# A change to a kernel

A Trainium2 kernel in raw Bass. Each change is traced through the code before it is run; then its result is given, and at the end why.

## The inputs

From the reference program:

~~~python
D_MODEL = 1024
BATCH = 1
SEQ = 1024
DEPTH = 1
PLE_DIM = 256
EPS = 1e-6
GLA_HEADS = 4
GLA_DK = 64
GLA_DV = 128
GLA_RANK = 16
GLA_TAU = 16.0
GLA_CHUNK = 64
GLA_WIDTH = GLA_HEADS * GLA_DV
NSA_HEADS = 8
NSA_KV_HEADS = 2
NSA_GROUP = NSA_HEADS // NSA_KV_HEADS
NSA_DH = 64
NSA_WIDTH = NSA_HEADS * NSA_DH
NSA_KVW = NSA_KV_HEADS * NSA_DH
CMP_LEN = 32
CMP_STRIDE = 16
CMP_HIDDEN = 2 * NSA_DH
SLC_BLOCK = 64
SLC_TOPN = 16
WINDOW = 512
Q_BLOCK = 128
N_BRANCH = 3
ROPE_THETA = 500000.0
ROPE_DIM = NSA_DH // 4
MIX_WIDTH = GLA_WIDTH + NSA_WIDTH
SPLIT_SIZES = [
    GLA_HEADS * GLA_DK,
    GLA_HEADS * GLA_DK,
    GLA_WIDTH,
    GLA_RANK,
    GLA_WIDTH,
    NSA_WIDTH,
    NSA_KVW, NSA_KVW,
    NSA_KVW, NSA_KVW,
    NSA_KVW, NSA_KVW,
    NSA_HEADS * N_BRANCH,
    NSA_WIDTH,
]
IN_WIDTH = int(sum(SPLIT_SIZES))
SPLIT_POINTS = [int(v) for v in np.cumsum(SPLIT_SIZES)[:-1]]
kernel_name = "hymba_gla_nsa_sandwich_ple"
_drawn_inputs = setup_inputs
def setup_inputs(seed: int = 0) -> dict:
    key = jax.random.key(seed)
    ks = jax.random.split(key, 24)
    f32 = jnp.float32
    def nrm(k, shape, scale):
        return jax.random.normal(k, shape, f32) * scale
    def gain(k, shape):
        return 1.0 + 0.01 * jax.random.normal(k, shape, f32)
    L = DEPTH
    return {
        "x": nrm(ks[0], (BATCH, SEQ, D_MODEL), 1.0),
        "p": nrm(ks[1], (DEPTH, BATCH, SEQ, PLE_DIM), 1.0),
        "pre_norm": gain(ks[2], (L, D_MODEL)),
        "w_in": nrm(ks[3], (L, D_MODEL, IN_WIDTH), D_MODEL ** -0.5),
        "gla_a_up": nrm(ks[4], (L, GLA_RANK, GLA_HEADS * GLA_DK), GLA_RANK ** -0.5),
        "gla_a_bias": nrm(ks[5], (L, GLA_HEADS * GLA_DK), 0.1),
        "gla_out_norm": gain(ks[6], (L, GLA_DV)),
        "cmp_pos_k": nrm(ks[7], (L, CMP_LEN, NSA_DH), 0.02),
        "cmp_w1_k": nrm(ks[8], (L, CMP_LEN * NSA_DH, CMP_HIDDEN), (CMP_LEN * NSA_DH) ** -0.5),
        "cmp_w2_k": nrm(ks[9], (L, CMP_HIDDEN, NSA_DH), CMP_HIDDEN ** -0.5),
        "cmp_pos_v": nrm(ks[10], (L, CMP_LEN, NSA_DH), 0.02),
        "cmp_w1_v": nrm(ks[11], (L, CMP_LEN * NSA_DH, CMP_HIDDEN), (CMP_LEN * NSA_DH) ** -0.5),
        "cmp_w2_v": nrm(ks[12], (L, CMP_HIDDEN, NSA_DH), CMP_HIDDEN ** -0.5),
        "w_out": nrm(ks[13], (L, MIX_WIDTH, D_MODEL), MIX_WIDTH ** -0.5),
        "post_norm": gain(ks[14], (L, D_MODEL)),
        "ple_proj": nrm(ks[15], (L, PLE_DIM, D_MODEL), PLE_DIM ** -0.5),
        "ple_gate": nrm(ks[16], (L, D_MODEL, D_MODEL), D_MODEL ** -0.5),
        "ple_norm": gain(ks[17], (L, D_MODEL)),
    }
def setup_inputs(seed=0):
    import zlib
    import numpy as np
    out = dict(_drawn_inputs(seed))
    spreads = {}
    factors = {'pre_norm': 4.432,
     'gla_out_norm': 46.924,
     'cmp_pos_k': 90.107,
     'cmp_pos_v': 157.159,
     'post_norm': 124.55,
     'ple_norm': 200.0,
     'gla_a_bias': 2.776}
    for name, (base, spread) in spreads.items():
        noise = np.random.default_rng([zlib.crc32(name.encode()), seed]).standard_normal(out[name].shape)
        drawn = base * np.exp(spread * noise) if base else spread * noise
        out[name] = __import__('jax').numpy.asarray(drawn.astype(out[name].dtype))
    for name, factor in factors.items():
        out[name] = (out[name] * factor).astype(out[name].dtype)
    return out
~~~

## The kernel

This version passes the check below. Parts that the changes do not touch are left out, as marked.

~~~python
from contextlib import ExitStack
import numpy as np
import concourse.bass as bass
from concourse import mybir
F32 = mybir.dt.float32
F32R = mybir.dt.float32r
BF16 = mybir.dt.bfloat16
U16 = mybir.dt.uint16
U32 = mybir.dt.uint32
ALU = mybir.AluOpType
ACT = mybir.ActivationFunctionType
P = 128
SEQ, DM = 1024, 1024
NT = SEQ // P
KD = DM // P
EPS = 1e-6
GH, GDK, GDV, RANK = 4, 64, 128, 16
NH, NKV, DH = 8, 2, 64
GRP = NH // NKV
CLEN, CSTR = 32, 16
NCMP = (SEQ - CLEN) // CSTR + 1
# ... lines 22 to 35 left out
def shape_constants():
# ... lines 37 to 53 left out
    low = 0xF14A
    m = np.zeros((P, M_END), np.uint16)
    m[:, SEQ - P:SEQ] = np.where(k <= q, 0, low)
    m[:, M_WIN:M_WIN + P] = np.where(k > q, 0, low)
    m[:, M_WIN + (WT - 1) * P:M_WIN + WT * P] = np.where(k <= q, 0, low)
    i = np.arange(M_END - M_CMP)[None, :] - 7 * 8
    m[:, M_CMP:] = np.where(i * CSTR + CLEN - 1 <= q, 0, low)
# ... lines 61 to 65 left out
def chunk_plan():
    return [("gqk", True, KD, 8, 512), ("gv", False, KD, 8, 512), ("kv3", False, KD, 8, 512),
            ("nq", False, KD, 8, 512), ("ag", True, KD, 6, 304), ("gz", False, KD, 8, 512),
# ... lines 69 to 72 left out
def build_program(nc, a):
    chunks = chunk_plan()
    cidx = {c[0]: i for i, c in enumerate(chunks)}
# ... lines 76 to 81 stand in the diff
    def region(kb):
        at = used[0]
        used[0] += int(kb * 1024)
        return at
    def sb(name, shape, dt, at):
        return nc.alloc_sbuf_tensor_at(name, shape, dt, offset=at)
    R1 = region(64)
    R2 = region(18)
    R3 = region(32)
    R4 = region(22)
    R5 = region(16)
# ... lines 93 to 97 left out
    raw = sb("w_raw", [P, RAW, 512], F32, R2)
    Wh = sb("w_hi", [P, SPLIT, 512], F32R, R2 + 6144)
    Wl = sb("w_lo", [P, SPLIT, 512], F32R, R2 + 12288)
    GQK = sb("gla_qkT", [P, 4, SEQ], F32, R3)
    GV = sb("gla_v", [P, NT, 512], F32, R3 + 16384)
    KSW = sb("rot_keys", [P, NT, 4, DH], F32, R4)
# ... lines 104 to 110 stand in the diff
    NZ = sb("nsa_zT", [P, 4, SEQ], F32, R6 + 16384)
    W1 = sb("cmp_w1", [P, 2, 16, P], F32, R7)
    GZ = sb("gla_z", [P, NT, 512], F32, R7)
    small = [R8]
    def sm(name, shape, dt=F32, size=4):
        n = size
        for s in shape[1:]:
            n *= s
        at = small[0]
        small[0] += (n + 31) // 32 * 32
        assert small[0] <= R8 + int(7.9 * 1024)
        return sb(name, shape, dt, at)
    CT = sm("consts", [P, C_END])
    gpre = sm("pre_gain", [P, KD])
# ... lines 125 to 131 stand in the diff
    RG = sm("gate_over_sum", [P, 4 * 48])
    ident = CT[:, C_ID:C_ID + P]
    W2 = sm("cmp_w2", [P, 2, DH])
    PB = sm("cmp_pos", [P, 2, 16])
# ... lines 136 to 150 left out
    QP = [sb(f"gla_q_pairs{i}", [P, 2, NT, 2, P // 2], F32, at) for i, at in enumerate((R2 + 10240, R1 + 16384))]
    GM = sb("gla_masks", [P, len(LEVELS), P], F32, R2)
    DG = sb("gla_diag", [P, NT, GH], F32, R2 + 9728)
    GS = sb("gla_state", [P, 2, 2, P], F32, R2 + 4608)
    GBL = sb("gla_decay_last", [P, 2, NT], F32, R2 + 6656)
    GSS = sb("gla_ss", [P, 3, NT * GH], F32, R2 + 6784)
    GSQ = sb("gla_sq", [P, GH, P], F32, R2 + 10240)
    QS = sb("qT_hi_lo", [P, NH, SEQ], F32R, R1)
    K1 = sb("kT_hi_hi", [P, 4, SEQ], F32R, R1 + 32768)
    K2 = sb("kT_lo_lo", [P, 4, SEQ], F32R, R1 + 49152)
# ... lines 161 to 168 stand in the diff
    OB = sb("o_low_half", [64, 512], F32, R6 + 4096)
    OT = sb("o_sum", [P, 2, P], F32, R6 + 6144)
    MGh = sb("mix_glaT_hi", [P, 4, SEQ], F32R, R1)
# ... lines 172 to 182 left out
    SQ = sb("squares", [P, 2, DM], F32, R5 + 8192)
    PR = sb("p_tok", [P, NT, PLE], F32, R5)
# ... lines 185 to 187 left out
    def bank(i):
        return PSUM[:, i, :]
    def sem(name):
        return ctx.enter_context(nc.semaphore(name))
# ... lines 192 to 202 left out
    s_wlo = sem("w_lo_made")
    s_wused = sem("w_used")
    s_bank = sem("bank_done")
# ... lines 206 to 212 stand in the diff
    s_cmp = sem("cmp_hidden")
    s_csig = sem("cmp_sigmoid")
    s_ch = sem("cmp_silu")
# ... lines 216 to 223 stand in the diff
    s_h = sem("x_again_in")
    s_pin = sem("p_in")
    s_gn = sem("gains_in")
# ... lines 227 to 230 left out
    s_z = sem("gla_z_made")
# ... lines 232 to 258 left out
    s_exp = sem("probs")
    s_rg = sem("gate_over_sum")
    s_norm = sem("probs_scaled")
# ... lines 262 to 269 stand in the diff
    s_nend = sem("nsa_tile_end")
    s_mtr = sem("mix_turned")
    s_mhi = sem("mixT_hi")
# ... lines 273 to 290 left out
    def reader(c, b):
        name = chunks[c][0]
        if name in plain:
            return "A" if b % 2 == 0 else "D"
        if name == "ag":
            return "A" if b in (0, 1, 2, 4) else "D"
        return "A" if name in ("pgA", "pgB") else "D"
    order = [(c, b) for c in range(len(chunks)) for b in range(chunks[c][3])]
    read_count = {}
    n_read = {"A": 0, "D": 0}
# ... lines 301 to 304 left out
    def wait_read(eng, c, b):
        eng.wait_ge(s_eva if reader(c, b) == "A" else s_evd, read_count[c, b])
    def wait_chunk_read(eng, c):
        last = {reader(c, b): b for b in range(chunks[c][3])}
        for b in last.values():
            wait_read(eng, c, b)
# ... lines 311 to 313 left out
    def place(c, b):
        col, t = divmod(b, 4)
        return t + 4 * (chunks[c][0][2] == "B"), slice(512 * col, 512 * col + 512)
    used_count = []
    for c, k in piece:
        used_count.append((used_count[-1] if used_count else 0) + (k < final_piece(c)))
    def wait_used(eng, i):
        c, k = piece[i]
        if k < final_piece(c):
            eng.wait_ge(s_wused, used_count[i])
        elif k == chunks[c][2] - 1:
            eng.wait_ge(s_bank, bank0[c + 1])
        else:
            eng.wait_ge(s_bank, bank0[c] + 4)
    def raw_count(i):
        return sum(16 * (3 if chunks[piece[j][0]][0] == "ag" else 1) for j in range(i % RAW, i + 1, RAW))
    def halves(ap, z, first):
        v = ap.rearrange("p c (n z) -> p (c n) z", z=z)
        return v[:, :, 0:z // 2] if first else v[:, :, z // 2:z]
    def decay_queries(eng, lev, par):
        z, r = LEVELS[lev], slice(64 * par, 64 * par + 64)
# ... lines 335 to 337 left out
        return eng.tensor_tensor(out, second(XB[r, lev % 2]), second(GQK[r, 0:2]), ALU.mult)
    qorder = [t for i in reversed(range(NT // 2)) for t in (NT - 1 - i, i)]
    TRING, ORING = 2, 2
    steps = [(kv, qt, br) for kv in range(NKV) for qt in qorder for br in range(3)]
    def span(qt, br):
        if br == 0:
            return 0, NCMP
        n = qt + 1 if br == 1 else min(qt + 1, WT)
        return (qt + 1 - n) * P, n * P
    units = []
    first_unit = []
    for s, (kv, qt, br) in enumerate(steps):
        first_unit.append(len(units))
# ... lines 351 to 356 stand in the diff
        ops, after = {}, {}
        for s, step in enumerate(steps):
            nk = span(*step[1:])[1]
            for g in range(GRP):
                n = GRP * s + g
                ops["score", n] = "P", 0.83 * nk + 60, s
                after["score", n] = [("mask_max", n - 2)]
                ops["mask_max", n] = "V", 1.04 * nk + 120, s
                after["mask_max", n] = [("score", n), ("turn", first_unit[s - 5] - 1 if s >= 6 else -1)]
                ops["exponent", n] = "A", 0.83 * nk + 250, s
                after["exponent", n] = [("mask_max", n)]
                e = scaler[step[2]][g]
                ops["scale" + e, n] = e if e != "P" else "G", {"V": 0.6, "A": 0.83, "P": 3.6}[e] * nk + 150, s
                after["scale" + e, n] = [("gate", s)]
            ops["gate", s] = "V", 250, s
            after["gate", s] = [("exponent", GRP * s + GRP - 1)]
# ... lines 373 to 392 stand in the diff
        while len(line) < len(ops):
            best = None
            for rank, kind in enumerate(kinds):
                if not queue[kind]:
                    continue
                op = kind, queue[kind][0]
                deps = [d for d in after[op] if d in ops]
                if any(d not in end for d in deps):
                    continue
                eng, dur, s = ops[op]
                start = max([free[eng]] + [end[d] + 200 for d in deps])
# ... lines 404 to 407 left out
            eng, dur, _ = ops[op]
            free[eng] = end[op] = start + dur
            queue[op[0]].pop(0)
            line.append(op)
        return line
    timeline = attention_timeline()
    scaled = {"V": s_normd, "A": s_norma, "P": s_norm}
    stacks = [("k", h, half) for h in range(4) for half in range(2)] + [("c", 0, 0)] \
        + [("q", h, half) for h in range(4) for half in range(2)]
    def probs(s):
        kv, qt, br = steps[s]
        return (PCM, PSL, PWN)[br][:, (s // 3) % 2]
    def spread(copy, b):
        n, half = divmod(b - 2, 2)
        ps, t0 = bank(b), half * 512
        for kv in range(NKV):
            src = ps[64 * kv:64 * kv + 64]
            copy(DC[0:64, n, kv, t0:t0 + 512], src)
            ins = copy(DC[64:128, n, kv, t0:t0 + 511], src[:, 1:512]) if t0 == 0 else \
                copy(DC[64:128, n, kv, t0 - 1:t0 + 511], src)
# ... lines 428 to 430 left out
    def _(sp):
# ... lines 432 to 436 left out
        def load_piece(i):
# ... lines 438 to 442 left out
            if name in wide:
                k, half = divmod(k, 2)
# ... lines 445 to 476 left out
        sp.wait_ge(s_pv, len(units))
# ... lines 478 to 492 left out
    def _(pe):
        pe.wait_ge(s_const, 32)
        for half in range(2):
            pe.wait_ge(s_xn, 4 * half + 4)
# ... lines 497 to 504 left out
        def project(name, tokens, ready=None):
            c = cidx[name]
            _, moving, kt, banks, _ = chunks[c]
            cuts = [(0, 48), (48, 176), (176, 304)] if name == "ag" else \
                [(m * P, (m + 1) * P) for m in range(4)]
            for k in range(kt):
                i = piece0[c] + k
                pe.wait_ge(s_wlo, i + 1)
                wh, wl = Wh[:, i % SPLIT], Wl[:, i % SPLIT]
                kk, col = divmod(k, 2) if name in wide else (k, 0)
                first, final = kk == 0, k >= final_piece(c)
                xh, xl = tokens(kk)
                for b in range(4 * col, 4 * col + 4) if name in wide else range(banks):
                    if first and ready:
                        ready(b)
                    elif first and c > 0 and b < chunks[c - 1][3]:
                        wait_read(pe, c - 1, b)
                    if moving:
                        lo, hi = cuts[b // 2]
                        ts = slice(b % 2 * 512, b % 2 * 512 + 512)
                        ops = ((wh[:, lo:hi], xh[:, ts]), (wh[:, lo:hi], xl[:, ts]), (wl[:, lo:hi], xh[:, ts]))
                        out = bank(b)[0:hi - lo, :]
                    else:
                        t = place(c, b)[0] if name in wide else b
                        ts = slice(t * P, t * P + P)
                        ops = ((xh[:, ts], wh), (xh[:, ts], wl), (xl[:, ts], wh))
                        out = bank(b)
                    for n, (lhs, rhs) in enumerate(ops):
                        mm = pe.matmul(out, lhs, rhs, start=(first and n == 0), stop=(final and n == 2))
                    if final:
                        mm.then_inc(s_bank, 1)
                if not final:
                    mm.then_inc(s_wused, 1)
        def xt(k):
            return XTh[:, k], XTl[:, k]
        def first_xt(k):
            pe.wait_ge(s_xlo, KD + k + 1)
            return xt(k)
        project("gqk", first_xt, lambda b: pe.wait_ge(s_xlo, KD + b + 1))
        for name in ("gv", "kv3", "nq", "ag"):
            project(name, xt)
# ... lines 546 to 562 left out
        for ct in range(2):
            for half in range(2):
                pe.matmul(bank(ct * 2 + half), GAU[32:32 + RANK, ct * P:(ct + 1) * P],
                          AG[32:32 + RANK, half * 512:half * 512 + 512],
# ... lines 567 to 570 left out
        mm.then_inc(s_cht, 1)
        pe.wait_ge(s_chc, 1)
        for n in range(2):
            for kv in range(NKV):
# ... lines 575 to 581 stand in the diff
        for t in range(NT):
            for ct in range(2):
                mm = pe.matmul(bank(7)[:, t * GH + 2 * ct:t * GH + 2 * ct + 2],
                               ATT[:].rearrange("p t h q -> p (t h q)")[:, ct * SEQ + t * P:ct * SEQ + (t + 1) * P],
# ... lines 586 to 630 left out
        for u in range(len(stacks)):
            kind, h, half = stacks[u]
# ... lines 633 to 636 left out
            for i in range(4):
                t = 4 * half + i
                if kind == "q":
                    mm = pe.transpose(bank(u % 8)[:, i * P:(i + 1) * P],
                                      NQ[:, t, 2 * h:2 * h + 2].rearrange("p h d -> p (h d)"), ident)
                elif kind == "k":
                    for r in (slice(0, 64), slice(64, 128)):
                        mm = pe.matmul(bank(u % 8)[r, i * P:(i + 1) * P], KSW[:, t, h], ident,
                                       start=True, stop=True)
            if kind == "c":
                for kv in range(NKV):
                    for r in (slice(0, 64), slice(64, 128)):
                        mm = pe.matmul(bank(u % 8)[r, kv * 64:kv * 64 + NCMP], KCN[0:NCMP, kv],
                                       ident[0:NCMP, 0:NCMP], start=True, stop=True)
            mm.then_inc(s_qtr, 1)
        pe.wait_ge(s_qlo, len(stacks))
        def scores(n):
            s, g = divmod(n, GRP)
            kv, qt, br = steps[s]
            k0, nk = span(qt, br)
            if n >= 2:
                pe.wait_ge(s_ttr, n - 1)
            lhs = QS[:, kv * GRP + g, qt * P:(qt + 1) * P]
            for c0 in range(0, nk, 512):
                w = min(512, nk - c0) if br else NCMP + 1
                out = bank(n % 2 * 2 + c0 // 512)[:, 0:w]
                if br == 0:
                    kk = [KC1[:, kv], KC2[:, kv]]
                else:
                    ks = slice(k0 + c0, k0 + c0 + w)
                    kk = [K1[:, (br - 1) * NKV + kv, ks], K2[:, (br - 1) * NKV + kv, ks]]
# ... lines 668 to 670 left out
        def turn(u):
            s, i = units[u]
            kv, qt, br = steps[s]
            if i == 0:
# ... lines 675 to 699 stand in the diff
            elif kind == "turn":
                turn(n)
            elif kind == "values":
                values(n)
        pe.wait_ge(s_ttr, GRP * len(steps))
        for u in range(8):
            if u == 6:
                pe.wait_ge(s_oev, 2 * NT)
# ... lines 708 to 717 left out
        project("woA", mixed, lambda b: pe.wait_ge(s_mlo, b + 1))
# ... lines 719 to 725 left out
        project("woB", mixed, lambda b: pe.wait_ge(s_pplo, b - 3) if b >= 4 else wait_read(pe, cidx["woA"], b))
# ... lines 727 to 742 left out
        project("pgA", turned_h(0), lambda b: pe.wait_ge(s_hlo, b + 1))
        turn_h(1)
        project("ppA", turned_p, lambda b: pe.wait_ge(s_hlo, KD + b + 1))
# ... lines 746 to 748 left out
    def _(act):
        chain = [0]
        def link(ins):
            chain[0] += 1
            ins.then_inc(s_a, 1)
            act.wait_ge(s_a, chain[0])
        act.wait_ge(s_const, 32)
        for t in SUM_ACT:
            act.wait_ge(s_x[t], 16)
            link(act.activation(GQK[:, 0], XN[:, t], ACT.Square, accum_out=st[:, 0, t:t + 1]))
        def split_hi(i):
# ... lines 760 to 764 left out
            act.activation(Wh[:, i % SPLIT, 0:w], raw[:, i % RAW, 0:w], ACT.Copy).then_inc(s_whi, 1)
        for u in range(2 * KD):
            half, k = divmod(u, KD)
# ... lines 768 to 771 left out
            act.activation(XTh[:, k, half * 512:half * 512 + 512], bank(u % 8), ACT.Copy,
                           scale=gpre[:, k:k + 1]).then_inc(s_xhi, 1)
        def read_out(c):
            name = chunks[c][0]
            for b in range(chunks[c][3]):
                ps, done = bank(b), bank0[c] + b + 1
                mine = reader(c, b) == "A"
                out = None
                if name in plain and mine:
                    act.wait_ge(s_bank, done)
                    scale = 1.0
                    if name == "gqk":
                        out = GQK[:, b // 2, b % 2 * 512:b % 2 * 512 + 512]
                        scale = GDK ** -0.5 if b < 4 else 1.0
                    elif name == "gv":
                        out = GV[:, b]
                    elif name == "nq":
                        out = NQ[:, b].rearrange("p h d -> p (h d)")
                    else:
                        t, cols = place(c, b)
                        out = MIX[:, t, cols]
                    act.activation(out, ps, ACT.Copy, scale=scale).then_inc(s_eva, 1)
# ... lines 794 to 801 stand in the diff
                    if b < 2:
                        cols = slice(b * 512, b * 512 + 512)
                        act.activation(AG[0:24, cols], ps[0:24], ACT.Sigmoid)
                        act.activation(AG[32:48, cols], ps[32:48], ACT.Copy).then_inc(s_eva, 1)
                    else:
                        spread(lambda o, i_: act.activation(o, i_, ACT.Copy), b).then_inc(s_eva, 1)
                elif name in ("gz", "nz"):
# ... lines 809 to 811 left out
                    elif name == "nz":
                        wait_read(act, cidx["gz"], 6 + b)
                    act.activation(SG[:, b % 2], ps, ACT.Sigmoid).then_inc(s_sig, 1)
                elif name in ("pgA", "pgB"):
# ... lines 816 to 818 left out
        def softplus(n):
            if n == 0:
                act.wait_ge(s_z, 4)
# ... lines 822 to 824 left out
            if n == 1:
                act.activation(GLS[:], GLS[:], ACT.Exp, scale=-1.0).then_inc(s_soft, 1)
            else:
                act.activation(GLS[:], GLS[:], ACT.Ln, bias=1.0).then_inc(s_sp, 1)
        def chunk_work(c, start):
            for k in range(start, chunks[c][2]):
# ... lines 831 to 833 left out
                if chunks[c][0] == "gz" and k in (2, 3, 4):
                    softplus(k - 2)
        for c in range(cidx["woA"]):
            chunk_work(c, 2 if c == 0 else 0)
            if chunks[c][0] == "ag":
                read_out(c)
                act.wait_ge(s_cmp, 1)
                for n in range(2):
# ... lines 842 to 848 stand in the diff
            act.activation(QTI[:], GB[:], ACT.Exp, scale=1.0 / 16).then_inc(s_dec_t, 1)
            act.activation(GBL[:], GB[:].rearrange("p c (t j) -> p c t j", j=P)[:, :, :, P - 1], ACT.Exp,
                           scale=1.0 / 16)
            act.wait_ge(s_ddk, 1)
            act.activation(KTI[:], KTI[:], ACT.Exp, scale=1.0 / 16).then_inc(s_dec_t, 1)
        for lev, z in enumerate(LEVELS):
            x = XB[:, lev % 2]
            act.wait_ge(s_dec_d, lev + 1)
            act.activation(halves(x, z, True), halves(x, z, True), ACT.Exp, scale=-1.0 / 16)
            act.activation(halves(x, z, False), halves(x, z, False), ACT.Exp, scale=1.0 / 16).then_inc(s_dec_e, 1)
            if lev == 1:
                decays_to_ends()
        for w in range(4):
            act.wait_ge(s_kt, w + 1)
            act.activation(KTN[:, 2 * w:2 * w + 2].rearrange("p t c -> p (t c)"), bank(w),
                           ACT.Copy).then_inc(s_ktn, 1)
        for t in range(NT):
            act.wait_ge(s_o, t + 1)
            b = 4 + 2 * (t % 2)
            link(act.activation(OG[:, t].rearrange("p (c r d) -> p r c d", c=2, r=2),
                                PSUM[:, b:b + 2, 0:256].rearrange("p r (c d) -> p r c d", c=2), ACT.Copy))
# ... lines 870 to 873 left out
        for u, (kind, h, half) in enumerate(stacks):
            act.wait_ge(s_qtr, u + 1)
            cols, ps = slice(half * 512, half * 512 + 512), bank(u % 8)
            if kind == "q":
                for par in range(2):
                    ins = act.activation(QS[0:64, 2 * h + par, cols], ps[64 * par:64 * par + 64], ACT.Copy)
            elif kind == "k":
                ins = act.activation(K1[:, h, cols], ps, ACT.Copy)
            else:
                ins = act.activation(KC1[:, :, 0:NCMP], ps[:, 0:P].rearrange("p (c j) -> p c j", c=2)[:, :, 0:NCMP],
                                     ACT.Copy)
            ins.then_inc(s_qhi, 1)
        def exponent(n):
            s, g = divmod(n, GRP)
            kv, qt, br = steps[s]
            nk = span(qt, br)[1]
# ... lines 890 to 902 stand in the diff
                act.wait_ge(s_oev, j)
            act.activation(OB[:], bank(6 + j % ORING)[64:128], ACT.Copy).then_inc(s_ob, 1)
        def scale_act(n):
            s, g = divmod(n, GRP)
            nk = span(*steps[s][1:])[1]
# ... lines 908 to 920 stand in the diff
            act.wait_ge(s_mtr, u + 1)
            act.activation(MGh[:, u // 2, u % 2 * 512:u % 2 * 512 + 512], bank(u), ACT.Copy).then_inc(s_mhi, 1)
            if u in (3, 5):
# ... lines 924 to 933 left out
        def turn_p():
            for u in range(4):
                act.wait_ge(s_ptr, u + 1)
                act.activation(pTh[:, u // 2, u % 2 * 512:u % 2 * 512 + 512], bank(4 + u),
                               ACT.Copy).then_inc(s_pphi, 1)
# ... lines 939 to 942 left out
        def turn_h(group):
            for k in range(KD):
                act.wait_ge(s_htr, KD * group + k + 1)
                act.activation(HTh[:, k, 512 * group:512 * group + 512], bank(k), ACT.Copy).then_inc(s_hhi, 1)
# ... lines 947 to 950 left out
        def split_nsa():
            act.wait_ge(s_nend, 2 * NT)
            for m in range(4):
                act.activation(MNh[:, m], NZ[:, m], ACT.Copy).then_inc(s_nhi, 1)
# ... lines 955 to 962 left out
    def _(pool):
# ... lines 964 to 971 left out
        for group in range(2):
            ts = slice(4 * group, 4 * group + 4)
            pool.wait_ge(s_a, sum(t < ts.stop for t in SUM_ACT))
            pool.wait_ge(s_ssq_d, sum(t < ts.stop for t in SUM_DVE))
            inverse_rms(st[:, 1, ts], st[:, 2, ts], st[:, 0, ts], DM, 4, s_rms)
        def split_lo(i):
# ... lines 978 to 980 left out
            pool.tensor_tensor(Wl[:, i % SPLIT, 0:w], raw[:, i % RAW, 0:w],
                               Wh[:, i % SPLIT, 0:w].bitcast(F32), ALU.subtract).then_inc(s_wlo, 1)
# ... lines 983 to 985 left out
        for t in range(NT):
            wait_read(pool, cidx["gz"], t)
# ... lines 988 to 1006 left out
        for t in range(NT):
            pool.wait_ge(s_og, t + 1)
            ts = slice(GH * t, GH * t + GH)
            inverse_rms(GSS[:, 1, ts], GSS[:, 2, ts], GSS[:, 0, ts], GDV, GH, s_orms)
        for n in [n for kind, n in timeline if kind == "scaleP"]:
            s, g = divmod(n, GRP)
            nk = span(*steps[s][1:])[1]
# ... lines 1014 to 1016 left out
        for i in range(piece0[cidx["woA"]], len(piece)):
            split_lo(i)
            for name, stats, total, n, done in (("woB", st, s_hss, 4, s_hr), ("pgA", st, s_hss, 8, s_hr),
                                                ("pgB", st2, s_ess, 4, s_er)):
                if i == piece0[cidx[name]] + 5:
                    pool.wait_ge(total, n)
                    ts = slice(n - 4, n)
                    inverse_rms(stats[:, 1, ts], stats[:, 2, ts], stats[:, 0, ts], DM, 4, done)
        for t in range(4, NT):
            pool.wait_ge(s_ess, t + 1)
            ts = slice(t, t + 1)
            inverse_rms(st2[:, 1, ts], st2[:, 2, ts], st2[:, 0, ts], DM, 1, s_er)
    @block.vector
    def _(dve):
        chain = [0]
        def link(ins):
            chain[0] += 1
            ins.then_inc(s_d, 1)
            dve.wait_ge(s_d, chain[0])
# ... lines 1036 to 1041 left out
            dve.tensor_tensor_reduce(GV[:, 0:2].rearrange("p a b -> p (a b)"), XN[:, t], XN[:, t], 1.0, 0.0,
                                     ALU.mult, ALU.add, st[:, 0, t:t + 1]).then_inc(s_ssq_d, 1)
        def scale_x(group):
            dve.wait_ge(s_rms, group + 1)
# ... lines 1046 to 1051 stand in the diff
        sum_squares(2)
        for u in range(2 * KD):
            half, k = divmod(u, KD)
            if u == 2:
                scale_x(1)
            cols = slice(half * 512, half * 512 + 512)
            dve.wait_ge(s_xhi, u + 1)
            dve.scalar_tensor_tensor(XTl[:, k, cols], bank(u % 8), gpre[:, k:k + 1],
                                     XTh[:, k, cols].bitcast(F32), ALU.mult, ALU.subtract).then_inc(s_xlo, 1)
        def read_out(c):
            name = chunks[c][0]
            for b in range(chunks[c][3]):
# ... lines 1064 to 1067 left out
                if name in plain:
                    dve.wait_ge(s_bank, done)
                    if name == "gqk":
                        out = GQK[:, b // 2, b % 2 * 512:b % 2 * 512 + 512]
                        if b < 4:
                            dve.tensor_scalar(out, ps, GDK ** -0.5, None, ALU.mult).then_inc(s_evd, 1)
                            continue
                    elif name == "gv":
                        out = GV[:, b]
                    elif name == "nq":
                        out = NQ[:, b].rearrange("p h d -> p (h d)")
                    else:
                        t, cols = place(c, b)
                        out = MIX[:, t, cols]
                    dve.tensor_copy(out, ps).then_inc(s_evd, 1)
# ... lines 1083 to 1090 stand in the diff
                elif name in ("gz", "nz"):
                    dve.wait_ge(s_sig, b + 1 + (8 if name == "nz" else 0))
                    out = GZ[:, b] if name == "gz" else NZ[:, b // 2, b % 2 * 512:b % 2 * 512 + 512]
                    dve.tensor_tensor(out, ps, SG[:, b % 2], ALU.mult).then_inc(s_evd, 1)
                elif name in ("ppA", "ppB"):
# ... lines 1096 to 1098 left out
                    dve.tensor_tensor(g, ps, g, ALU.mult).then_inc(s_evd, 1)
        def rotate(x, cos, sin, n):
# ... lines 1101 to 1112 left out
            link(dve.tensor_tensor(t2, x2, sin, ALU.mult))
            dve.tensor_tensor(x1, x1, cos, ALU.mult)
            link(dve.tensor_tensor(x2, x2, cos, ALU.mult))
            dve.tensor_tensor(x1, x1, t2, ALU.subtract)
            link(dve.tensor_tensor(x2, x2, t1, ALU.add))
        def raise_rank(ct):
            for half in range(2):
                dve.wait_ge(s_la, 2 * ct + half + 1)
                dve.tensor_scalar(GLZ[:, ct, half * 512:half * 512 + 512], bank(2 * ct + half),
                                  GBI[:, ct:ct + 1], None, ALU.add).then_inc(s_z, 1)
# ... lines 1123 to 1127 left out
        for c in range(cidx["woA"]):
            read_out(c)
            name = chunks[c][0]
            if name == "kv3":
                rotate(KSW[:], *tables(4), P)
            elif name == "nq":
                wait_chunk_read(dve, c)
                rotate(NQ[:], *tables(NH), P)
            elif name == "ag":
# ... lines 1137 to 1141 left out
                link(dve.tensor_copy(GT[:].rearrange("p t h b -> p (t h b)"), bank(5)[:, 0:NT * 24]))
# ... lines 1143 to 1145 left out
                dve.wait_ge(s_cht, 1)
                for n in range(2):
                    ins = dve.tensor_copy(HCT[:, n, 0:CROWS], bank(6 + n)[:, 0:CROWS])
# ... lines 1149 to 1158 stand in the diff
                dve.wait_ge(s_sp, 1)
                link(dve.scalar_tensor_tensor(GLZ[:], GLZ[:], 0.0, GLS[:], ALU.min, ALU.subtract))
                one = CT[:, C_ONE:C_ONE + 1].to_broadcast([P, P])
                for ct in range(2):
                    for t in range(NT):
                        ts = slice(t * P, (t + 1) * P)
# ... lines 1165 to 1169 left out
        def level_diff(lev):
# ... lines 1171 to 1174 left out
            dve.tensor_tensor(XB[:, lev % 2].rearrange("p c (n z) -> p (c n) z", z=z), b2,
                              b2[:, :, z // 2 - 1:z // 2].to_broadcast([P, 2 * SEQ // z, z]),
                              ALU.subtract).then_inc(s_dec_d, 1)
# ... lines 1178 to 1184 left out
        dve.tensor_tensor(KTI[:].rearrange("p c (t j) -> p (c t) j", j=P),
                          b3[:, :, P - 1:P].to_broadcast([P, 2 * NT, P]), b3, ALU.subtract).then_inc(s_ddk, 1)
# ... lines 1187 to 1191 left out
        link(dve.tensor_copy(DG[:].rearrange("p t h -> p (t h)"), bank(7)[:, 0:NT * GH]))
        for t in range(NT):
            ins = dve.tensor_tensor(ATT[:, t], ident.unsqueeze(1).to_broadcast([P, GH, P]),
# ... lines 1195 to 1214 left out
        def scale_output(t):
            dve.wait_ge(s_orms, t + 1)
            dve.wait_ge(s_gain, t + 1)
            for h in range(GH):
                hs = slice(h * P, (h + 1) * P)
                i = t * GH + h
                ins = dve.scalar_tensor_tensor(GZ[:, t, hs], OG[:, t, hs], GSS[:, 2, i:i + 1], GZ[:, t, hs],
                                               ALU.mult, ALU.mult)
            ins.then_inc(s_gend, 1)
        for t in range(NT - 1):
# ... lines 1225 to 1228 left out
            for ct in range(2):
                for par in range(2):
                    r = slice(64 * par, 64 * par + 64)
# ... lines 1232 to 1234 left out
                    else:
                        ins = dve.scalar_tensor_tensor(new, GS[r, t % 2, ct], GBL[r, ct, t:t + 1], add,
                                                       ALU.mult, ALU.add)
            ins.then_inc(s_st, 1)
            if t >= 1:
                scale_output(t - 1)
        scale_output(NT - 2)
# ... lines 1242 to 1247 stand in the diff
            if kind == "q":
                for par in range(2):
                    ins = dve.tensor_tensor(QS[64:128, 2 * h + par, cols], ps[64 * par:64 * par + 64],
                                            QS[0:64, 2 * h + par, cols].bitcast(F32), ALU.subtract)
            elif kind == "k":
                ins = dve.tensor_tensor(K2[:, h, cols], ps, K1[:, h, cols].bitcast(F32), ALU.subtract)
            else:
                ins = dve.tensor_tensor(KC2[:, :, 0:NCMP],
                                        ps[:, 0:P].rearrange("p (c j) -> p c j", c=2)[:, :, 0:NCMP],
                                        KC1[:, :, 0:NCMP].bitcast(F32), ALU.subtract)
            ins.then_inc(s_qlo, 1)
        dve.wait_ge(s_mk, 16)
        def mask_max(n):
            s, g = divmod(n, GRP)
            kv, qt, br = steps[s]
            nk = span(qt, br)[1]
            m0 = {0: M_CMP + 7 * 8 - 8 * qt, 1: SEQ - nk, 2: M_WIN + WT * P - nk}[br]
            dve.wait_ge(s_qk, n + 1)
            if g == 0 and s >= 6:
                dve.wait_ge(s_pt, first_unit[s - 5])
            ps = PSUM[:, n % 2 * 2:n % 2 * 2 + 2].rearrange("p a b -> p (a b)")[:, 0:nk]
            dve.tensor_tensor_reduce(probs(s)[:, g, 0:nk], ps, MK[:, m0:m0 + nk].bitcast(BF16),
                                     -(DH ** -0.5), 3.0e38, ALU.add, ALU.min,
                                     NM[:, n:n + 1]).then_inc(s_ttr, 1)
        def gate_over_sum(s):
            kv, qt, br = steps[s]
            n = slice(GRP * s, GRP * s + GRP)
            dve.wait_ge(s_exp, GRP * (s + 1))
            link(dve.reciprocal(RG[:, n], SU[:, n]))
            dve.tensor_tensor(RG[:, n], RG[:, n], GT[:, qt, kv * GRP:(kv + 1) * GRP, br],
                              ALU.mult).then_inc(s_rg, 1)
        def scale_dve(n):
            s, g = divmod(n, GRP)
            nk = span(*steps[s][1:])[1]
# ... lines 1282 to 1293 stand in the diff
            o = bank(6 + j % ORING)[0:64].rearrange("p (a r q) -> p a r q", a=2, r=2)
            ob = OB[:].rearrange("p (a r q) -> p a r q", a=2, r=2)
            for par in range(2):
                ins = dve.tensor_tensor(OT[64 * par:64 * par + 64], o[:, :, par], ob[:, :, par], ALU.add)
            ins.then_inc(s_oev, 1)
            dve.wait_ge(s_oev, j + 1)
            z = NZ[:, 2 * kv:2 * kv + 2, qt * P:(qt + 1) * P]
            dve.tensor_tensor(z, z, OT[:], ALU.mult).then_inc(s_nend, 1)
        for kind, n in timeline:
            if kind == "mask_max":
                mask_max(n)
            elif kind == "gate":
# ... lines 1306 to 1313 stand in the diff
            cols = slice(u % 2 * 512, u % 2 * 512 + 512)
            dve.wait_ge(s_mhi, u + 1)
            dve.tensor_tensor(MGl[:, u // 2, cols], bank(u), MGh[:, u // 2, cols].bitcast(F32),
                              ALU.subtract).then_inc(s_mlo, 1)
        for m in range(4):
            dve.wait_ge(s_nhi, m + 1)
            dve.tensor_tensor(MNl[:, m], NZ[:, m], MNh[:, m].bitcast(F32), ALU.subtract).then_inc(s_nlo, 1)
        def add_normed(x, t, stats, gain, done):
            link(dve.scalar_tensor_tensor(TMP[:, t % 3], x[:, t], stats[:, 2, t:t + 1], gain[:],
# ... lines 1323 to 1328 left out
        def turn_h(group):
            for k in range(KD):
                cols = slice(group * 512, group * 512 + 512)
                dve.wait_ge(s_hhi, KD * group + k + 1)
                dve.tensor_tensor(HTl[:, k, cols], bank(k), HTh[:, k, cols].bitcast(F32),
                                  ALU.subtract).then_inc(s_hlo, 1)
        read_out(cidx["woA"])
        for u in range(4):
            cols = slice(u % 2 * 512, u % 2 * 512 + 512)
            dve.wait_ge(s_pphi, u + 1)
            dve.tensor_tensor(pTl[:, u // 2, cols], bank(4 + u), pTh[:, u // 2, cols].bitcast(F32),
                              ALU.subtract).then_inc(s_pplo, 1)
# ... lines 1341 to 1375 left out
~~~

## The check

Each version is built for the chip and then run in the instruction-level simulator with its race detector on. The run must end, and the outputs must be finite and agree with the reference within bounds. A version can fail by a data race, a semaphore race, a deadlock, NaN or inf, wrong values, a read of memory that it has not written, or a refusal by the build. The simulator fills memory that was never written with NaN and refuses most reads of bytes that still belong to an earlier tile.

## Change 1, to the kernel above

~~~diff
--- before.py
+++ after.py
@@ -76,6 +76,7 @@
     piece0 = [sum(c[2] for c in chunks[:i]) for i in range(len(chunks) + 1)]
     bank0 = [sum(c[3] for c in chunks[:i]) for i in range(len(chunks) + 1)]
     RAW, SPLIT = 3, 3
+    PRING = 6
     ctx = ExitStack()
     base = (nc.sbuf_base + 31) // 32 * 32
     used = [base]
@@ -104,7 +105,7 @@
     AG = sb("gate_rank_T", [P, SEQ], F32, R4 + 8192)
     SG = sb("sigmoid_tmp", [P, 2, 512], F32, R4 + 8192)
     RT = sb("rot_tmp", [P, 3, 512], F32, R4 + 16384)
-    VS = sb("v_hi_lo", [P, NT, 2, NKV, P], F32R, R5)
+    VS = sb("nsa_v", [P, NT, 2, NKV, DH], F32, R5)
     XN = sb("x_tok", [P, NT, DM], F32, R6)
     NQ = sb("nsa_q", [P, NT, NH, DH], F32, R6)
     DC = sb("cmp_in", [P, 2, NKV, SEQ], F32, R6 + 16384)
@@ -125,7 +126,7 @@
     st = sm("stats", [P, 3, 8])
     st2 = sm("stats_gated", [P, 3, 8])
     GT = sm("gates", [P, NT, NH, 3])
-    VC = sm("vc_hi_lo", [P, NKV, P], F32R)
+    VC = sm("vc", [P, NKV, DH])
     KCN = sm("kc_tok", [P, NKV, DH])
     NM = sm("neg_max", [P, 4 * 48])
     SU = sm("exp_sum", [P, 4 * 48])
@@ -161,8 +162,8 @@
     PSL = sb("p_slc", [P, 2, GRP, SEQ], F32, R3)
     PWN = sb("p_win", [P, 2, GRP, WT * P], F32, R4)
     PCM = sb("p_cmp", [P, 2, GRP, 64], F32, R4 + 20480)
-    PTh = sb("pT_hi", [P, 4, 512], F32R, R2)
-    PTl = sb("pT_lo", [P, 4, 512], F32R, R2 + 8192)
+    PT = sb("pT", [P, PRING, 512], F32, R2)
+    PTC = sb("pT_cmp", [P, 2, 512], F32, R2 + 12288)
     KC1 = sb("kcT_hi_hi", [P, NKV, 64], F32R, R2 + 16384)
     KC2 = sb("kcT_lo_lo", [P, NKV, 64], F32R, R2 + 16896)
     MK = sb("masks", [P, M_END], U16, R6)
@@ -206,7 +207,7 @@
     s_eva = sem("bank_read_act")
     s_evd = sem("bank_read_dve")
     s_sig = sem("sigmoid_made")
-    s_vhi = sem("v_hi_made")
+    s_vhi = sem("keys_copied")
     s_gain = sem("gla_z_gained")
     s_d = sem("dve_chain")
     s_a = sem("act_chain")
@@ -216,8 +217,8 @@
     s_cht = sem("cmp_turned")
     s_chc = sem("cmp_hT")
     s_cout = sem("cmp_out")
-    s_cvh = sem("cmp_v_hi")
-    s_cend = sem("cmp_end")
+    s_cvh = sem("cmp_v_copied")
+    s_cend = sem("cmp_k_copied")
     s_mean = sem("pool_mean")
     s_gm = sem("gla_masks_in")
     s_mk = sem("masks_in")
@@ -262,8 +263,10 @@
     s_normd = sem("probs_scaled_dve")
     s_norma = sem("probs_scaled_act")
     s_pt = sem("probs_turned")
-    s_phi = sem("pT_hi_made")
-    s_plo = sem("pT_lo_made")
+    s_pta = sem("pT_made_act")
+    s_ptd = sem("pT_made_dve")
+    s_ptz = sem("pT_cmp_zeroed")
+    s_vcz = sem("cmp_v_zeroed")
     s_pv = sem("pv_done")
     s_ob = sem("o_half_copied")
     s_oev = sem("o_read")
@@ -351,6 +354,25 @@
         units += [(s, i) for i in range(-(-span(qt, br)[1] // P))]
     first_unit.append(len(units))
     scaler = ("PPPP", "VPAP", "VPAP")
+    def copier(u):
+        return "A" if u % 5 in (1, 3) else "V"
+    copied = [sum(copier(w) == copier(u) for w in range(u + 1)) for u in range(len(units))]
+    def compressed(u):
+        return steps[units[u][0]][2] == 0
+    def slot(u):
+        ring = PTC if compressed(u) else PT
+        n = sum(compressed(w) == compressed(u) for w in range(u))
+        return ring[:, n % (2 if compressed(u) else PRING)]
+    def slot_before(u):
+        same = [w for w in range(u) if compressed(w) == compressed(u)]
+        n = 2 if compressed(u) else PRING
+        return paired_end(same[-n]) if len(same) >= n else -1
+    def paired_end(u):
+        return min(u | 1, len(units) - 1)
+    def pair(u):
+        return (u - 1, u) if u % 2 else (u,)
+    def wait_copied(eng, u):
+        eng.wait_ge(s_pta if copier(u) == "A" else s_ptd, copied[u])
     def scaled_count(e, s):
         return sum(scaler[br].count(e) for _, _, br in steps[:s + 1])
     def attention_timeline():
@@ -373,20 +395,21 @@
         for u, (s, i) in enumerate(units):
             j = s // 3
             ops["turn", u] = "P", 430, s
-            after["turn", u] = [("scale" + scaler[steps[s][2]][g], GRP * s + g) for g in range(GRP)] \
-                + [("low", u - TRING)]
-            ops["high", u] = "A", 600, s
-            after["high", u] = [("turn", u), ("values", u - 4)]
-            ops["low", u] = "V", 720, s
-            after["low", u] = [("high", u)]
-            ops["values", u] = "P", 430, s
-            after["values", u] = [("low", u), ("output", j - ORING)]
+            after["turn", u] = [("scale" + scaler[steps[s][2]][g], GRP * s + g) for g in range(GRP)]
+            if u >= TRING:
+                after["turn", u].append(("copy" + copier(u - TRING), u - TRING))
+            c = "copy" + copier(u)
+            ops[c, u] = copier(u), {"A": 520, "V": 600}[copier(u)], s
+            after[c, u] = [("turn", u), ("values", slot_before(u))]
+            if u % 2 or u + 1 == len(units):
+                ops["values", u] = "P", 950, s
+                after["values", u] = [("copy" + copier(w), w) for w in pair(u)] + [("output", j - ORING)]
         for j in range(2 * NT):
             ops["half", j] = "A", 600, 3 * j + 2
-            after["half", j] = [("values", first_unit[3 * j + 3] - 1), ("output", j - 1)]
+            after["half", j] = [("values", paired_end(first_unit[3 * j + 3] - 1)), ("output", j - 1)]
             ops["output", j] = "V", 900, 3 * j + 2
             after["output", j] = [("half", j)]
-        kinds = ["values", "half", "output", "low", "high", "turn", "gate", "scaleV", "scaleA", "scaleP",
+        kinds = ["values", "half", "output", "copyV", "copyA", "turn", "gate", "scaleV", "scaleA", "scaleP",
                  "exponent", "mask_max", "score"]
         queue = {k: sorted(n for kind, n in ops if kind == k) for k in kinds}
         free, end, line = {"P": 0, "V": 0, "A": 0, "G": 0}, {}, []
@@ -575,7 +598,13 @@
                 mm = pe.matmul(bank(6 + n)[0:NCMP, kv * DH:(kv + 1) * DH],
                                HCT[:, n, kv * 64:kv * 64 + NCMP], W2[:, n], start=True, stop=True)
         mm.then_inc(s_cout, 1)
-        project("gz", xt, lambda b: pe.wait_ge(s_cend, 1) if b >= 5 else pe.wait_ge(s_z, 4))
+        def compressed_read(b):
+            if b >= 5:
+                pe.wait_ge(s_cend, 1)
+                pe.wait_ge(s_cvh, 1)
+            else:
+                pe.wait_ge(s_z, 4)
+        project("gz", xt, compressed_read)
         project("nz", xt)
         wait_chunk_read(pe, cidx["nz"])
         pe.wait_ge(s_prod, 1)
@@ -675,25 +704,25 @@
                 for e in sorted(set(scaler[br])):
                     pe.wait_ge(scaled[e], scaled_count(e, s))
             if u >= TRING:
-                pe.wait_ge(s_plo, u - TRING + 1)
+                wait_copied(pe, u - TRING)
             n = min(P, span(qt, br)[1])
             for g in range(GRP):
                 mm = pe.transpose(bank(4 + u % TRING)[0:n, g * P:(g + 1) * P],
                                   probs(s)[:, g, i * P:i * P + n], ident)
             mm.then_inc(s_pt, 1)
         def values(u):
-            s, i = units[u]
-            kv, qt, br = steps[s]
-            first = br == 0
-            last = u + 1 == len(units) or (units[u + 1][0] // 3 != s // 3)
-            j = s // 3
-            if first and j >= ORING:
-                pe.wait_ge(s_oev, j - ORING + 1)
-            pe.wait_ge(s_plo, u + 1)
-            n = NCMP if br == 0 else P
-            v = VC[0:n, kv] if br == 0 else VS[:, span(qt, br)[0] // P + i, br - 1, kv]
-            pe.matmul(bank(6 + j % ORING), v, PTh[0:n, u % 4], start=first, stop=False)
-            pe.matmul(bank(6 + j % ORING), v, PTl[0:n, u % 4], start=False, stop=last).then_inc(s_pv, 1)
+            for w in pair(u):
+                s, i = units[w]
+                kv, qt, br = steps[s]
+                j = s // 3
+                if w == first_unit[3 * j] and j >= ORING:
+                    pe.wait_ge(s_oev, j - ORING + 1)
+                wait_copied(pe, w)
+                half = slice(64 * (w % 2), 64 * (w % 2) + 64)
+                v = VC[:, kv] if br == 0 else VS[:, span(qt, br)[0] // P + i, br - 1, kv]
+                pe.matmul(bank(6 + j % ORING)[half], v, slot(w), start=(w < first_unit[3 * j] + 2),
+                          stop=(w >= first_unit[3 * j + 3] - 2)).then_inc(s_pv, 1)
+        pe.wait_ge(s_ptz, 1)
         for kind, n in timeline:
             if kind == "score":
                 scores(n)
@@ -794,8 +823,7 @@
                 elif name == "kv3":
                     act.wait_ge(s_bank, done)
                     v = ps.rearrange("p (r w c) -> p r w c", r=2, w=2)
-                    act.activation(KSW[:, b].rearrange("p (r c) d -> p r (c d)", r=2), v[:, :, 0], ACT.Copy)
-                    act.activation(VS[:, b, :, :, 0:DH], v[:, :, 1].rearrange("p r (c d) -> p r c d", c=2),
+                    act.activation(KSW[:, b].rearrange("p (r c) d -> p r (c d)", r=2), v[:, :, 0],
                                    ACT.Copy).then_inc(s_vhi, 1)
                 elif name == "ag" and mine:
                     act.wait_ge(s_bank, done)
@@ -842,7 +870,8 @@
                     ins = act.activation(SC[0:CROWS, n], bank(6 + n)[0:CROWS, 0:P], ACT.Sigmoid)
                 ins.then_inc(s_csig, 1)
                 act.wait_ge(s_cout, 1)
-                act.activation(VC[0:NCMP, :, 0:DH], bank(7)[0:NCMP, 0:P].rearrange("p (c d) -> p c d", c=2),
+                act.wait_ge(s_vcz, 1)
+                act.activation(VC[0:NCMP], bank(7)[0:NCMP, 0:P].rearrange("p (c d) -> p c d", c=2),
                                ACT.Copy).then_inc(s_cvh, 1)
         read_out(cidx["nz"])
         def decays_to_ends():
@@ -890,13 +919,13 @@
             act.wait_ge(s_ttr, n + 1)
             act.activation(probs(s)[:, g, 0:nk], probs(s)[:, g, 0:nk], ACT.Exp, bias=NM[:, n:n + 1],
                            scale=-1.0, accum_out=SU[:, n:n + 1]).then_inc(s_exp, 1)
-        def tile_hi(u):
+        def copy_act(u):
             s, i = units[u]
             n = min(P, span(*steps[s][1:])[1])
             act.wait_ge(s_pt, u + 1)
-            if u >= 4:
-                act.wait_ge(s_pv, u - 3)
-            act.activation(PTh[0:n, u % 4], bank(4 + u % TRING)[0:n], ACT.Copy).then_inc(s_phi, 1)
+            if slot_before(u) >= 0:
+                act.wait_ge(s_pv, slot_before(u) + 1)
+            act.activation(slot(u)[0:n], bank(4 + u % TRING)[0:n], ACT.Copy).then_inc(s_pta, 1)
         def output_half(j):
             act.wait_ge(s_pv, first_unit[3 * (j + 1)])
             if j:
@@ -908,13 +937,14 @@
             act.wait_ge(s_rg, s + 1)
             x = probs(s)[:, g, 0:nk]
             act.activation(x, x, ACT.Copy, scale=RG[:, n:n + 1]).then_inc(s_norma, 1)
+        act.wait_ge(s_ptz, 1)
         for kind, n in timeline:
             if kind == "exponent":
                 exponent(n)
             elif kind == "scaleA":
                 scale_act(n)
-            elif kind == "high":
-                tile_hi(n)
+            elif kind == "copyA":
+                copy_act(n)
             elif kind == "half":
                 output_half(n)
         for u in range(8):
@@ -1046,6 +1076,7 @@
             for t in range(4 * group, 4 * group + 4):
                 dve.wait_ge(s_x[t], 16)
                 dve.tensor_scalar(XN[:, t], XN[:, t], st[:, 2, t:t + 1], None, ALU.mult).then_inc(s_xn, 1)
+        dve.memset(VC[:], 0.0).then_inc(s_vcz, 1)
         sum_squares(0)
         sum_squares(1)
         scale_x(0)
@@ -1083,8 +1114,7 @@
                 elif name == "kv3":
                     dve.wait_ge(s_vhi, b + 1)
                     v = ps.rearrange("p (r w c) -> p r w c", r=2, w=2)[:, :, 1]
-                    dve.tensor_tensor(VS[:, b, :, :, DH:P], v.rearrange("p r (c d) -> p r c d", c=2),
-                                      VS[:, b, :, :, 0:DH].bitcast(F32), ALU.subtract).then_inc(s_evd, 1)
+                    dve.tensor_copy(VS[:, b].rearrange("p r c d -> p r (c d)"), v).then_inc(s_evd, 1)
                 elif name == "ag":
                     dve.wait_ge(s_bank, done)
                     spread(lambda o, i_: dve.tensor_copy(o, i_), b).then_inc(s_evd, 1)
@@ -1149,10 +1179,8 @@
                 ins.then_inc(s_chc, 1)
                 raise_rank(1)
                 dve.wait_ge(s_cout, 1)
-                link(dve.tensor_copy(KCN[0:NCMP].rearrange("p c d -> p (c d)"), bank(6)[0:NCMP, 0:P]))
-                dve.wait_ge(s_cvh, 1)
-                dve.tensor_tensor(VC[0:NCMP, :, DH:P], bank(7)[0:NCMP, 0:P].rearrange("p (c d) -> p c d", c=2),
-                                  VC[0:NCMP, :, 0:DH].bitcast(F32), ALU.subtract).then_inc(s_cend, 1)
+                dve.tensor_copy(KCN[0:NCMP].rearrange("p c d -> p (c d)"), bank(6)[0:NCMP, 0:P]).then_inc(s_cend, 1)
+                dve.wait_ge(s_cend, 1)
                 sh = [NCMP, NKV, ROT]
                 rotate(KCN[0:NCMP], CT[0:NCMP, C_CCOS:C_CCOS + ROT].unsqueeze(1).to_broadcast(sh),
                        CT[0:NCMP, C_CSIN:C_CSIN + ROT].unsqueeze(1).to_broadcast(sh), NCMP)
@@ -1242,6 +1270,7 @@
         scale_output(NT - 1)
         for kc in (KC1, KC2):
             dve.memset(kc[:, :, NCMP:NCMP + 1].bitcast(F32), 0.0)
+        dve.memset(PTC[:], 0.0).then_inc(s_ptz, 1)
         for u, (kind, h, half) in enumerate(stacks):
             dve.wait_ge(s_qhi, u + 1)
             cols, ps = slice(half * 512, half * 512 + 512), bank(u % 8)
@@ -1282,12 +1311,13 @@
             dve.wait_ge(s_rg, s + 1)
             x = probs(s)[:, g, 0:nk]
             dve.tensor_scalar(x, x, RG[:, n:n + 1], None, ALU.mult).then_inc(s_normd, 1)
-        def tile_lo(u):
+        def copy_dve(u):
             s, i = units[u]
             n = min(P, span(*steps[s][1:])[1])
-            dve.wait_ge(s_phi, u + 1)
-            dve.tensor_tensor(PTl[0:n, u % 4], bank(4 + u % TRING)[0:n], PTh[0:n, u % 4].bitcast(F32),
-                              ALU.subtract).then_inc(s_plo, 1)
+            dve.wait_ge(s_pt, u + 1)
+            if slot_before(u) >= 0:
+                dve.wait_ge(s_pv, slot_before(u) + 1)
+            dve.tensor_copy(slot(u)[0:n], bank(4 + u % TRING)[0:n]).then_inc(s_ptd, 1)
         def output_tile(j):
             kv, qt, _ = steps[3 * j]
             dve.wait_ge(s_ob, j + 1)
@@ -1306,8 +1336,8 @@
                 gate_over_sum(n)
             elif kind == "scaleV":
                 scale_dve(n)
-            elif kind == "low":
-                tile_lo(n)
+            elif kind == "copyV":
+                copy_dve(n)
             elif kind == "output":
                 output_tile(n)
         for u in range(8):
~~~

### Trace

1. The hunks, in order.
- `PRING = 6`.
- `VS` becomes F32 `[P, NT, 2, NKV, DH]` at R5, and `VC` becomes F32 `[P, NKV, DH]`.
- `PTh`/`PTl` become `PT` (six slots at R2) and `PTC` (two slots at R2+12288).
- `s_phi`/`s_plo` go. `s_pta`, `s_ptd`, `s_ptz` and `s_vcz` arrive.
- Helpers `copier`, `copied`, `slot`, `slot_before`, `paired_end`, `pair` and `wait_copied`.
- Timeline: `copyA`/`copyV`, and `values` in pairs.
- PE: `compressed_read`, the wait in `turn`, a new `values`, and a wait on `s_ptz`.
- ACT: the kv3 read, the `VC` write, `copy_act`, and a wait on `s_ptz`.
- DVE: memset of `VC`, the kv3 copy, the `KCN` copy, memset of `PTC`, and `copy_dve`.

2. Space. `PT` takes 6*512*4 = 12288 bytes, R2+0 to 12288. `PTC` takes 4096, to 16384. `KC1` starts at 16384 and `KC2` at 16896. No overlap. `VS` takes 8*2*2*64*4 = 8192 of R5's 16384. `VC` shrinks from 1024 to 512 bytes, so the `sm` assertion only loosens.

3. kv3. ACT writes `KSW[:, b]` from `v[:, :, 0]` (`[P,2,128]` on both sides) and raises `s_vhi`. DVE waits `s_vhi >= b+1`, then copies `[P,2,128]` into `VS[:, b]`. The two readers of one bank stay in sequence. Every byte of `VS` has a writer, and `s_evd` closes the bank for PE's next projection, so PE also knows `VS` is complete.

4. `VC`. Is any row unwritten, given that the operand is now `VC[:, kv]` with 128 rows? The first DVE instruction shown before `sum_squares(0)` zeroes all of it. ACT waits `s_vcz >= 1`, then writes rows 0..62. PE waits `s_cvh >= 1` inside gz at b = 5, long before attention. The chain memset, `s_vcz`, ACT, `s_cvh`, PE covers rows 63..127 too.

5. Banks 5 to 7 at gz. The old `s_cend` came after both cmp reads. The new one follows only the bank 6 read on DVE. Does bank 7 get overwritten under ACT's read? PE also waits `s_cvh` from b = 5 onward, which follows that read. Bank 5's reader, the `GT` copy, is linked earlier on DVE. `dve.wait_ge(s_cend, 1)` before `rotate(KCN...)` replaces the removed link, so the read-after-write has its semaphore. Closed.

6. Unit numbers. The parts are 8 for br 0, 36 for br 1, and 1+2+3+4+5*4 = 30 for br 2 (a window of 512 keys plus the diagonal tile). That makes 74 per kv and 148 in all. The last index, 147, is odd, so all units fall in pairs, the last being (146, 147). `s_pv` rises once per unit and ends at 148, matching `sp.wait_ge(s_pv, len(units))`.

7. First trips: qt = 7 has 1+8+5 = 14 units (0..13), and qt = 0 has 3 (14, 15, 16). For j = 0, u = 1 runs w = 0 on partitions 0:64 and w = 1 on 64:128, both with start. w = 12 and 13 have stop. For j = 1, w = 14 starts half 0, w = 15 starts and stops half 1, and w = 16 stops half 0. Pair (16, 17) crosses into j = 2. w = 16 goes to bank 7 and w = 17 to bank 6, half 1, after `s_oev >= 1`. w = 18 then starts half 0.

8. Can one start erase the other half's sum? The Trainium skill's PSUM page says a first matmul clears the bits of the bank only in the 32-partition quadrants it writes. Partitions 0:64 and 64:128 are different quadrants, so both groups may stand open. `output_half` copies rows 64:128 and `output_tile` adds rows 0:64, so the sum over even and odd units is the full product. Every j has at least three units, so both halves are always started.

9. Operands: stationary F32 `[128,64]`, moving F32 `[128,512]`, output 64 partitions of one bank starting at 0 or 64. Output start 64 is an allowed column tile, and 512 fp32 fills exactly one bank. Both operands are plain F32, as in the `GAU`/`AG` product, so no rounded-dtype producer is involved.

10. `PTC` rows. For br 0, n = 63, so the copies write rows 0..62 while PE reads 128. `dve.memset(PTC[:], 0.0)` covers the rest, and PE waits `s_ptz` before the timeline. ACT also waits it. DVE's copy waits `s_pt`, which PE raises only after `s_ptz`, so memset and copy are ordered. For br 1 and 2, n = 128 and all rows are written.

11. What did the memset overwrite? `QP[0]` spans R2+10240 to 18432, which contains `PTC`. DVE is then past `scale_output(NT - 1)`, which waits `s_orms >= 8`. That chain is PE `s_o` 8, ACT, `s_og`, Pool, `s_orms`. Pair-query matmuls precede the outputs on PE, and the Trainium skill's TensorE page states matmuls complete in program order. `GSQ` ends at 12288, below `PTC`. Some tile addresses are left out.

12. Slots. For an ordinary u the previous user is six ordinary units back. `same[-6]` is exactly that user, and `paired_end` adds at most one. The wait `s_pv >= slot_before + 1` therefore names a pair ended before u, so it is not circular. For `PTC`, the units at u = 0 and 14 use slots 0 and 1. The one at u = 17 reuses slot 0 and waits for `s_pv >= 2`. When the copying engine changes on a slot, PE had waited on the former copy before raising `s_pv`, so the writes are ordered.

13. Copy counts. u = 0, 2, 4 go to V with counts 1, 2, 3. u = 1, 3 go to A with counts 1, 2. u = 5 is V, 4. u = 6 is A, 3. Each kind is queued in sorted order and each semaphore has one engine raising it, so a count identifies its copy. `turn(u)` waits for copy u-2 before writing bank 4 + u%2, and the other bank is the one being read.

14. Deadlock. Timeline values(17) depends on copies 16 and 17 and `output` 0. half(1) depends on values 17, though at run time it needs only `s_pv >= 17`. Every run-time wait in the changed functions has an equal or stronger timeline edge. Each op is placed only after its edges, so per-engine orders come from one topological order. `s_ptz` is raised before the stacks, which need nothing from the attention loop.

15. End of attention. Banks 4 and 5 are reused by the mix transposes after every `values` has waited its copy. Banks 6 and 7 keep `s_oev >= 16`. Weight loading into R2 waits for all 148 increments, which follow every read of `PT` and `PTC`.

16. The riskiest new access is PE's 128-row read of `PTC` and `VC`, closed by the two memsets with `s_ptz` and the `s_vcz`/`s_cvh` chain. Next is the two-half accumulation, closed by the quadrant rule. No fault stands in the printed lines, and the forecast is a clean run with correct values.

Verdict before the run: it passes the check (chance of passing: 87 in 100).

### Result

The version failed with a data race.

~~~text
RaceCondition: Single-core race (core 0)
WRITE(o_sum_114) without proper synchronization with prior op READ(o_sum_114) which is DVE instruction #638, but this WRITE is only synchronized with DVE instructions through #637.
Prior Instruction I-8727 : DVE TensorTensor wait:S[o_read]>=7 out=[dt.float32@nsa_zT_64_set+896:[[4096, 128], [1024, 2], [1, 128]]] in=[dt.float32@nsa_zT_64_set+896:[[4096, 128], [1024, 2], [1, 128]], dt.float32@o_sum_114_set:[[256, 128], [1, 256]]] op=AluOpType.mult  update:S[nsa_tile_end]++1
Current Instruction I-8733 : DVE TensorTensor wait:S[o_half_copied]>=8 out=[dt.float32@o_sum_114_set:[[256, 64], [1, 256]]] in=[dt.float32@psum_set+3584:[[4096, 64], [256, 2], [1, 128]], dt.float32@o_low_half_113_set:[[512, 64], [256, 2], [1, 128]]] op=AluOpType.add 
~~~

## Trying a fix

The message sets the multiply of `output_tile(6)` (`o_read>=7`, `nsa_zT` offset 896, so qt = 7), DVE #638, against the add of `output_tile(7)` (`o_half_copied>=8`, PSUM offset 3584, so bank 7), which writes the same `OT`. The add waits only for `s_ob >= 8`. The half copy behind that count waits for `s_oev >= 7`, raised by the add of j = 6, one instruction before the multiply: #637. The multiply raises `s_nend`, which no printed wait before the add reads. Formerly the copies of `tile_lo` lay between the tiles; the new `paired_end` edges and copy order let outputs 6 and 7 (qt = 0, three units) come close, with no later DVE completion carried back. A repair that keeps the single-buffered `OT` must order the add after the previous multiply. A wait for `s_nend >= j` in `output_tile` does so for every j, including 15, whatever the timeline order.

~~~diff
--- before.py
+++ after.py
@@ -1321,4 +1321,6 @@
         def output_tile(j):
             kv, qt, _ = steps[3 * j]
+            if j:
+                dve.wait_ge(s_nend, j)
             dve.wait_ge(s_ob, j + 1)
             o = bank(6 + j % ORING)[0:64].rearrange("p (a r q) -> p a r q", a=2, r=2)
~~~

Each `output_tile` raises `s_nend` once, so before tile j the count is exactly j and the wait names the multiply of j - 1. That multiply is already issued on DVE, so no deadlock arises, and the final count of 16 stays. No space changes. The remaining risk is a second ordering fault in the other kv half or after attention, which this stop hid; the slot, bank and `OB` waits recounted show none, so a pass is likely. Chance of passing: 87 in 100.

The patched version passed the check.

The pass confirms that the wait for `s_nend` was what `OT` lacked between tiles 6 and 7, and that no report remains in either kv half; it was not run on a chip. The patch orders the two instructions that the message names, and the same pair for every other j, and takes back nothing of the change. Waiting for `s_nend >= j` in `output_half` instead of `s_oev` would serve too. Why outputs 6 and 7 lie close, and where `tile_lo` stood, rests on partly left-out timeline lines and is likely.

## Why change 1 failed

The deciding rule comes from the message: DVE program order alone does not count, and a wait or an explicit drain must cover the reader. In the passing kernel every unit had a `tile_lo` on DVE, and `values` waited `s_plo`; the last one of a tile, likely issued after the previous product, carried the proof. The Trainium skill's VectorE page reports stale values in a same-engine read-after-write. The pair here is a write-after-read, and the runs do not show whether it would do harm on a chip.

The trace in hindsight. No step visited `OT`. Step 8 mentions that `output_tile` "adds rows 0:64" and step 15 keeps "`s_oev >= 16`", but neither asked what orders the next add after the product that reads `OT`. The trace checked the copies' own slots and banks and never listed what the removed `s_plo` waits had also proved about DVE. Tile 7 has the units 71, 72 and 73, and `copier` gives A, V, A. Its last copy runs on ACT, and the one DVE copy was likely issued before the product.

Step 7 is false as well. `qorder` begins 4, 3, 5, 2, 6, 1, 7, 0, so the first tile has 11 units (0..10), the second 9, and pair (10, 11) is the first to cross. The compressed units in step 12 are 0, 11, 20, not 0, 14, 17; the wait `s_pv >= 2` for the third still holds. In step 14, `half` 1 depends on `values` 19, with `s_pv >= 20`, not on 17. Its edge from `output` 0 to `values` 17 is false too: units 16 and 17 belong to j = 1, and the first `values` that needs `output` 0 is `values` 21, at j = 2. Step 16 is false where it finds no fault in the printed lines: `output_tile` is printed, and it has no wait that covers the previous product.

To carry over. When a change moves some of one engine's work to another engine and drops its semaphore, check every single-buffered scratch tile on the first engine: the last read in one trip must be covered, directly or through another engine's waits, by a wait or an explicit drain before the next trip's write, above all on the shortest trip.
